# A change to a kernel

A Trainium2 kernel in raw Bass. Each change is traced through the code before it is run; then its result is given, and at the end why.

## The inputs

From the reference program:

~~~python
D_MODEL = 1024
BATCH = 1
SEQ = 1024
DEPTH = 1
D_MIX = D_MODEL
RET_HEADS = 4
RET_QK_DIM = 64
RET_V_DIM = 128
RET_QK = RET_HEADS * RET_QK_DIM
RET_WIDTH = RET_HEADS * RET_V_DIM
GDN_HEADS = 4
GDN_HEAD_DIM = 128
GDN_WIDTH = GDN_HEADS * GDN_HEAD_DIM
CONV_K = 4
CONV_CH = 3 * GDN_WIDTH
CHUNK = 128
ROPE_BASE = 10000.0
NORM_EPS = 1e-6
PEER_HEADS = 8
PEER_KEYS = 128
PEER_EXPERTS = PEER_KEYS * PEER_KEYS
PEER_QDIM = 256
PEER_HALF = PEER_QDIM // 2
PEER_TOPK = 16
PEER_BLOCK = 128
SPLITS = (RET_QK, RET_QK, RET_WIDTH, RET_WIDTH, GDN_WIDTH, GDN_WIDTH, GDN_WIDTH, GDN_WIDTH, GDN_HEADS, GDN_HEADS)
IN_COLS = sum(SPLITS)
kernel_name = 'hybrid_retention_gdn_peer'
_drawn_inputs = setup_inputs
def setup_inputs(seed: int = 0) -> dict:
    key = jax.random.key(seed)
    ks = jax.random.split(key, 16)
    f32 = jnp.float32
    def nrm(k, shape, scale):
        return jax.random.normal(k, shape, f32) * scale
    x = nrm(ks[0], (BATCH, SEQ, D_MODEL), 1.0)
    ln1_w = 1.0 + nrm(ks[1], (DEPTH, D_MODEL), 0.02)
    w_in = nrm(ks[2], (DEPTH, D_MODEL, IN_COLS), D_MODEL ** -0.5)
    ret_norm_w = 1.0 + nrm(ks[3], (DEPTH, RET_WIDTH), 0.02)
    conv_w = nrm(ks[4], (DEPTH, CONV_K, CONV_CH), CONV_K ** -0.5)
    A_log = jnp.log(jax.random.uniform(ks[5], (DEPTH, GDN_HEADS), f32, 1.0, 16.0))
    dt = jnp.exp(jax.random.uniform(ks[6], (DEPTH, GDN_HEADS), f32, np.log(1e-3), np.log(1e-1)))
    dt_bias = dt + jnp.log(-jnp.expm1(-dt))
    gdn_norm_w = 1.0 + nrm(ks[7], (DEPTH, GDN_HEAD_DIM), 0.02)
    w_out = nrm(ks[8], (DEPTH, D_MIX, D_MODEL), D_MIX ** -0.5)
    ln2_w = 1.0 + nrm(ks[9], (DEPTH, D_MODEL), 0.02)
    peer_wq = nrm(ks[10], (DEPTH, D_MODEL, PEER_HEADS * PEER_QDIM), D_MODEL ** -0.5)
    peer_keys = nrm(ks[11], (DEPTH, PEER_HEADS, 2, PEER_KEYS, PEER_HALF), PEER_HALF ** -0.5)
    peer_u = nrm(ks[12], (DEPTH, PEER_EXPERTS, D_MODEL), D_MODEL ** -0.5)
    peer_v = nrm(ks[13], (DEPTH, PEER_EXPERTS, D_MODEL), PEER_HEADS ** -0.5)
    lnf_w = 1.0 + nrm(ks[14], (D_MODEL,), 0.02)
    return {'x': x, 'ln1_w': ln1_w, 'w_in': w_in, 'ret_norm_w': ret_norm_w, 'conv_w': conv_w,
            'A_log': A_log, 'dt_bias': dt_bias, 'gdn_norm_w': gdn_norm_w, 'w_out': w_out,
            'ln2_w': ln2_w, 'peer_wq': peer_wq, 'peer_keys': peer_keys, 'peer_u': peer_u,
            'peer_v': peer_v, 'lnf_w': lnf_w}
def setup_inputs(seed=0):
    import zlib
    import numpy as np
    out = dict(_drawn_inputs(seed))
    spreads = {}
    factors = {'ret_norm_w': 43.566, 'gdn_norm_w': 40.732, 'lnf_w': 23.71, 'ln2_w': 17.854}
    for name, (base, spread) in spreads.items():
        noise = np.random.default_rng([zlib.crc32(name.encode()), seed]).standard_normal(out[name].shape)
        drawn = base * np.exp(spread * noise) if base else spread * noise
        out[name] = __import__('jax').numpy.asarray(drawn.astype(out[name].dtype))
    for name, factor in factors.items():
        out[name] = (out[name] * factor).astype(out[name].dtype)
    return out
~~~

## The kernel

This version passes the check below. Parts that the changes do not touch are left out, as marked.

~~~python
from contextlib import ExitStack
import concourse.bass as bass
import numpy as np
from concourse import mybir
ALU = mybir.AluOpType
ACT = mybir.ActivationFunctionType
AX = mybir.AxisListType.X
F32 = mybir.dt.float32
U32 = mybir.dt.uint32
P = 128
D = 1024
KT = D // P
SEQ = 1024
NCH = SEQ // P
H = 4
# ... lines 16 to 20 left out
PH, TOPK, KEYS = 8, 16, 128
# ... lines 22 to 30 left out
SLOW = {"E": 1, "kst": 2, "vb": 2, "weighed": 2, "NT": 3, "attn": 3}
# ... lines 32 to 54 left out
def uses_of(kind):
    joint, kind = kind.endswith("'"), kind.rstrip("'")
    def projection(name, event, m=1, i=0):
# ... lines 58 to 72 left out
    both = int(kind == "start")
# ... lines 74 to 80 left out
        for name, event in zip(LATE_NAMES, LATE_EVENTS):
# ... lines 82 to 90 left out
    mT0, mT1 = own(("mT0", "mT", 2, 0)), own(("mT1", "mT", 2, 1))
    outs, h2T = own(("out0", "x2", 2, 0), ("out1", "x2", 2, 1)), own(("h2T0", "h2T", 2, both), ("h2T1", "h2T", 2, 1))
# ... lines 93 to 121 left out
ALL_USES = [(n, *u) for n in range(NCH) for u in USES[key(n)]]
# ... lines 123 to 144 left out
class Chunk:
    def __init__(self, n):
        self.n, self.kind, self.pair = n, KIND[n], KIND[0:n].count("first")
        self.rows_loads = n + 1 - KIND[0:n + 1].count("second")
        self.set = int(self.kind == "second")
        self.joint = n in JOINT
        self.ahead = AHEAD[self.kind]
# ... lines 152 to 162 left out
    for what, n, last in STAGES:
# ... lines 164 to 187 left out
    for what, n, last in STAGES:
# ... lines 189 to 192 left out
            def turn():
                mark[0] += 1
                upto(first + (last - first) * sum(pieces[0:mark[0]]) / sum(pieces))
# ... lines 196 to 200 left out
def build(nc, x, w, w_ab, keysT, uv_tab, cols, rows, head_rows, tables, rope, qdec, small, out):
    with ExitStack() as ctx:
# ... lines 203 to 207 left out
        ident, causal, ones = (tab[:, i, :] for i in range(3))
# ... lines 209 to 211 left out
        ret_qdec = sb("ret_qdec", [2, P])
        smalls = sb("smalls", [10 + P // 4])
        stack = smalls[:, 10:]
        lnT = sb("lnT", [2, KT])
        conv_w = sb("conv_w", [12, 4])
        lnf_rows = sb("lnf_rows", [D // 2])
        headsb = sb("headsb", [2 * H])
        a_log, dt_bias = headsb[:, 0:H], headsb[:, H:2 * H]
        normw = sb("normw", [H + 1])
# ... lines 221 to 223 left out
        keys_sb = sb("keys_sb", [16, P])
        wbuf = [sb(f"wbuf{i}", [KT, WB]) for i in range(2)]
        acc = [sb(f"acc{i}", [D]) for i in range(2)]
        rowbuf = sb("rowbuf", [D])
        actT = sb("actT", [KT, P])
        actT_ahead = sb("actT_ahead", [KT, P])
# ... lines 230 to 245 left out
        conv = flat[:, 0:1536].rearrange("p (c t) -> p c t", t=P)
        norms = flat[:, 1536:2560].rearrange("p (c t) -> p c t", t=P)
# ... lines 248 to 255 left out
        NT, attnT, T, TT, Pm, kbe, vb, kbT = (half(i) for i in range(8))
# ... lines 257 to 260 left out
        picked = scores.rearrange("p a (b t) -> p (a b) t", t=TOPK)
# ... lines 262 to 267 left out
        piece = lambda i, k, dt=F32: area[:, i, 0:k * TOPK].bitcast(dt).rearrange("p (a b) -> p a b", b=TOPK)
        row = lambda i, dt=F32: area[:, i, :].bitcast(dt).rearrange("p (z s) -> p z s", z=2)
        top_v, top_if, best = piece(0, 16), piece(1, 16), piece(2, PH)
        sel, pos_f = row(3), row(4)
# ... lines 272 to 283 left out
        iota_f = sb("iota_f", [TOPK])
        st_later = sb("st_later", [5])
        bank = [ctx.enter_context(nc.psum_tensor(f"bank{i}", [P, 512], F32)) for i in range(BANKS + 2)]
# ... lines 287 to 296 left out
        for _, e, m, _, _ in USES["start"] + USES["alone"]:
            per_chunk[e] = m
        S = {e: sem(e) for e in per_chunk}
        chosen_rows, moved = sem("chosen_rows"), sem("moved")
        gate_in, gate_exp, routed, weighed = sem("gate_in"), sem("gate_exp"), sem("routed"), sem("weighed")
        full = sem("bank_full")
# ... lines 303 to 305 left out
        start_up, other_half = sem("start_up"), sem("other_half")
# ... lines 307 to 313 left out
        late_in, rope_loaded = sem("late_in"), sem("rope_loaded")
        N_FIRST, N_CONST, N_LATE = 2, 5, 4
        first_in = sem("first_in")
        def event(name, n, i=0):
            if name == "weighed":
                return weighed, chosen(n, i)
            if n in JOINT and name in TOGETHER:
                a = int(KIND[n] == "second")
                return S[name], (n - a) * per_chunk[name] + 2 * i + a + 1
            return S[name], n * per_chunk[name] + i + 1 - (name == "wT")
        def event_before(name, n):
            return S[name], n * per_chunk[name]
        def filled(eng, name, c):
            eng.wait_ge(full, PLACE[c.n, name] + 1)
            return bank_of[c.n, name]
# ... lines 329 to 351 left out
        def columns_of(n):
            return actT_ahead if later_of_two(n) else actT
# ... lines 354 to 369 left out
        def _(sp):
            sp.dma_start(rowbuf[:, :], x[0]).then_inc(x_loaded, 16)
            sp.dma_start(ident, tables[:, 0, :]).then_inc(first_in, 16)
            sp.dma_start(lnT[:, :, :], cols[:, 0:2 * KT].rearrange("p (z k) -> p z k", z=2)).then_inc(first_in, 16)
            loads = [0]
            def weights(blocks):
                for b in blocks:
# ... lines 377 to 380 left out
                    into, loaded = weight_home(k)
                    sp.dma_start(into, w[b]).then_inc(loaded, 16)
            weights(range(2))
            for dst, src in ((w_ab_sb[:, :, :], w_ab), (headsb[:, :], head_rows.partition_broadcast(P)),
                             (conv_w[:, :, :], cols[:, 2 * KT:2 * KT + 48].rearrange("p (c j) -> p c j", j=4)),
                             (tab[:, 1:, :], tables[:, 1:, :]), (normw[:, :], cols[:, 2 * KT + 48:])):
                sp.dma_start(dst, src).then_inc(const_in, 16)
            for n in range(NCH):
# ... lines 389 to 400 left out
                sp.dma_start(acc[n % 2][:, :], x[n]).then_inc(x2_loaded[n % 2], 16)
# ... lines 402 to 409 left out
        def _(pool):
            nc.gpsimd.iota(ids[0][:, 0, 0:TOPK], [[1, TOPK]], base=0, channel_multiplier=0).then_inc(start_up, 1)
            pool.wait_ge(start_up, 1)
            nc.gpsimd.tensor_copy(iota_f[:, :], ids[0][:, 0, 0:TOPK]).then_inc(start_up, 1)
# ... lines 414 to 429 left out
        def _(pe):
            pe.wait_ge(first_in, 16 * N_FIRST)
            mm, tr = nc.tensor.matmul, nc.tensor.transpose
# ... lines 433 to 454 left out
            def take_in_residual(n):
# ... lines 456 to 461 left out
                pe.wait_ge(*event("x2", n, 1))
# ... lines 463 to 483 left out
            def take(n, name):
                u = used[0]
                assert ALL_USES[u][:2] == (n, name), (ALL_USES[u], n, name)
                used[0] += 1
                able = [i for i, (_, e) in enumerate(queue) if e is None or e[1] != n or name not in HELD.get(e[0], ())]
                at_ = able[0]
                if name in EARLY_MIX:
                    at_ = min(able, key=lambda i: 0 if queue[i][1] is None else SLOW.get(queue[i][1][0], 0))
                free, freed = queue.pop(at_)
                if freed is not None:
                    pe.wait_ge(*event(*freed))
                _, _, taken, _, i, ahead = ALL_USES[u]
                queue.append((free, (taken, n + ahead, i)))
                bank_of[n, name] = free
                return free
            def given(ins):
                ins.then_inc(full, 1)
            def transposes(n, name, src, count):
                b = take(n, name)
                for i in range(count):
                    last = tr(b[:, P * i:P * i + P], src(i), ident)
                given(last)
            def weight_block():
                k = blk[0]
                blk[0] += 1
                at_, loaded = weight_home(k)
                pe.wait_ge(loaded, 16 * loads_of(BUFFER[k], k))
                return at_
            def project(n, name, product, sources, between, marks=("", "+")):
                banks = [take(n, name + mark) for mark, _ in zip(marks, sources)]
                for half_ in range(2):
                    wb = weight_block()
# ... lines 516 to 527 left out
            def cols_product(b, half_, wb, src):
                for i in range(2):
                    o = P * (2 * half_ + i)
                    for k in range(KT):
                        last = mm(b[:, o:o + P], wb[:, k, P * i:P * i + P], src[:, k, :],
                                  start=(k == 0), stop=(k == KT - 1))
                return last
            def by_head(n, name, lhs, rhs):
# ... lines 536 to 538 left out
                given(last)
            def all_rows(n, name, rhs):
                given(mm(take(n, name)[:, :], ones, rhs.rearrange("p h t -> p (h t)"), start=True, stop=True))
            def late_products():
                for i in range(4):
                    if i >= 2:
                        pe.wait_ge(*event(LATE_EVENTS[i - 2], 0))
                    for half_ in range(2):
                        wb = weight_block()
                        for k in range(KT):
                            last = mm(y_ps[i % 2][:, WB * half_:WB * half_ + WB], actT[:, k, :], wb[:, k, :],
                                      start=(k == 0), stop=(k == KT - 1))
                            if k == KT - 1:
                                last.then_inc(late_made if half_ else w_free, 1)
                            yield
                blocks = []
                for i in range(4):
                    if i % 2 == 0:
                        pe.wait_ge(*event(LATE_EVENTS[2 + i // 2], 0))
                    if i == 0:
                        pe.wait_ge(*event("mT", 0, 0))
                    blocks.append(weight_block())
                    for k in range(KT // 2):
                        out_product(blocks, i, k)
                        yield
                pe.wait_ge(*event("mT", 0, 1))
                for i in range(4):
                    for k in range(KT // 2, KT):
                        last = out_product(blocks, i, k)
                        if k == KT - 1:
                            last.then_inc(late_made if i % 2 else w_free, 1)
                        yield
            def out_product(blocks, i, k):
                return mm(y_ps[i // 2][:, WB * (i % 2):WB * (i % 2) + WB], actT_ahead[:, k, :], blocks[i][:, k, :],
                          start=(k == 0 and i % 2 == 0), stop=(k == KT - 1), skip_group_check=True)
            late = late_products()
            def scores_of(n, name, tiles, b=None):
                b = take(n, name) if b is None else b
                for i, t in enumerate(tiles):
                    last = mm(b[:, P * i:P * i + P], qT[:, t, :], keys_sb[:, t, :], start=True, stop=True)
                given(last)
            def joint_scores(n, j, b):
                pe.wait_ge(*event("qT", n, j))
                for i in range(4):
                    last = mm(b[:, P * i:P * i + P], queries(n, j)[:, i, :], keys_sb[:, 4 * j + i, :], start=True, stop=True)
                given(last)
# ... lines 585 to 605 left out
            def inputs(c, at):
# ... lines 607 to 610 left out
                for a in c.ahead:
                    pe.wait_ge(*event("x_norm", n + a))
                    rows_in = x_ahead if a else rowbuf
                    for j in range(2):
                        if n == 0 and j == 1:
                            pe.wait_ge(other_half, 1)
# ... lines 617 to 625 left out
                for a, src in zip(c.ahead, projected):
                    pe.wait_ge(*event("hT", n + a, 1))
# ... lines 628 to 641 left out
            def mix(c, dealt):
                n = c.n
                marks = [0]
                def turn():
                    dealt()
                    marks[0] += 1
                    if n == 0:
                        for _ in range(FILL.get(marks[0], 0)):
                            next(late)
# ... lines 651 to 655 left out
                pe.wait_ge(*event("silu_conv", n, 0))
                by_head(n, "kk", conv[:, 4:8, :], conv[:, 4:8, :])
                pe.wait_ge(*event("sq", n))
# ... lines 659 to 668 left out
                pe.wait_ge(*event("silu_conv", n, 2))
# ... lines 670 to 745 left out
                for h in range(H):
                    last = mm(b[:, P * h:P * h + P], TT[:, h, :], vb[:, h, :], start=True, stop=(n == 0))
                    if n > 0:
                        last = mm(b[:, P * h:P * h + P], wT[:, h, :], state_g[:, h, :], start=False, stop=True)
                given(last)
# ... lines 751 to 754 left out
                b = take(n, "gdn_out")
                for h in range(H):
                    if n > 0:
                        mm(b[:, P * h:P * h + P], qdT[:, h, :], state_g[:, h, :], start=True, stop=False)
                    last = mm(b[:, P * h:P * h + P], attnT[:, h, :], vnew[:, h, :], start=(n == 0), stop=True)
                given(last)
                by_head(n, "gdn_kv", kst, vnew)
                turn()
                pe.wait_ge(*event("mixed", n))
                if n == 0:
# ... lines 765 to 772 stand in the diff
                        mixed_transposes(j)
                    turn()
                    if key(n) == "first'":
                        return
                    pe.wait_ge(*event("mT", n, 1))
# ... lines 778 to 780 left out
                    for j in range(2):
                        project(n, f"out{j}", rows_product, [actT], turn)
                    turn()
                turn()
                for j in range(2):
                    pe.wait_ge(*event("x2", n, j))
# ... lines 787 to 803 stand in the diff
                turn()
                turn()
                for m, mark in ((n - 1, "-"), (n, "")):
                    for j in range(2):
                        pe.wait_ge(*event("x2", m, j))
                        transposes(n, f"h2T{j}" + mark, lambda i: acc[m % 2][:, P * (4 * j + i):P * (4 * j + i) + P], 4)
                    turn()
                pe.wait_ge(*event("h2T", n, 1))
                project(n, "q0", cols_product, [actT, actT_ahead], turn, ("-", ""))
                normed_rows(n, "-")
                next_joint_queries(n, 1, turn)
            def normed_rows(n, mark="", src=actT):
                for part in range(2):
                    b, t0 = take(n, f"rows{part}" + mark), 64 * part
                    for k in range(4):
                        for z in range(2):
                            last = mm(b[64 * z:64 * z + 64, P * k:P * k + P], src[:, 4 * z + k, t0:t0 + 64],
                                      ident, start=True, stop=True)
                    given(last)
            def to_quarters(n, g):
                a, z = GROUPS[n][g]
                mine, quads = slice(TOPK * a, TOPK * z), TOPK // 4 * (z - a)
# ... lines 826 to 831 left out
                for j in range(4):
                    into = free[:, 2 * quads * j:2 * quads * j + 2 * quads].rearrange("p (w k) -> p w k", w=2)
# ... lines 834 to 851 left out
            def route(n, move):
                waiting = [(SEARCH_END * z / PH + (-0.04 if n == 0 else 0.4 / length(n)), g) for g, (_, z) in enumerate(GROUPS[n])
                           ] if n >= 0 else []
                def at(f):
                    while waiting and waiting[0][0] <= f:
                        place, g = waiting.pop(0)
# ... lines 858 to 887 left out
        def _(act):
            A = nc.scalar.activation
            def peer_turn(step):
                if step < STEPS:
# ... lines 892 to 895 left out
                    for j in range(2):
                        made = A(gated[:, step % 2, j, :], stack, ACT.Copy,
                                 scale=gate[n % 2][:, 2 * half + j, quad:quad + 1])
# ... lines 899 to 901 left out
                    A(gelu[:, step % 2, :], dots[:, d0:d0 + 2], ACT.Gelu).then_inc(S["gelu"], 1)
# ... lines 903 to 906 left out
                    for j in range(2):
                        made = A(diag[:, (2 * step + j) % DIAGS, :], gated[:, step % 2, j, :], ACT.Copy,
                                 scale=gelu[:, step % 2, j:j + 1])
# ... lines 910 to 917 left out
            def spread_out(n, part, i):
# ... lines 919 to 922 left out
                A(h2[part][:, j, 512 * z:512 * z + 512], bank_of[n, f"rep{4 * part + i}"][:, :], ACT.Copy).then_inc(S["rep"], 1)
            def finish(n, part):
# ... lines 925 to 927 left out
                A(y_half[:, :], sums[n][part][:, :], ACT.Square, scale=D ** -0.5, accum_out=st[:, 58:59]).then_inc(S["yss"], 1)
            def root_of_half(n, part):
                act.wait_ge(*event("y_sum", n, part))
                A(st[:, 60:61], st[:, 59:60], ACT.Sqrt, bias=eps_col[:, 0:1]).then_inc(S["sqrt_y"], 1)
# ... lines 932 to 936 left out
                        act.dma_start(out[n][t0:t0 + 32, 512 * z:512 * z + 512], y_half[o:o + 32, :]).then_inc(y_stored[part], 16)
            upto = Stream(peer_turn)
            def heads(ap):
                return ap[:, :].rearrange("p (h t) -> p h t", t=P)
            def put(name, use, dst, c, f=ACT.Copy, **kw):
                A(dst, heads(filled(act, use, c)), f, **kw).then_inc(S[name], 1)
            def columns(name, use, dst, scale, c):
                b = filled(act, use, c)
                for i in range(4):
                    last = A(dst(i), b[:, P * i:P * i + P], ACT.Copy, scale=scale(i))
                last.then_inc(S[name], 1)
            def inputs(c, at):
                n, ahead = c.n, c.ahead
                at(0.14 * lead(n))
                if n == 0:
                    act.wait_ge(start_up, 3)
                    A(st[:, 84:85], eps_col[:, 0:1], ACT.Sqrt)
                mine = slice(0, D // 2 if n == 0 else D)
                junk = actT[:, :, :].rearrange("p k t -> p (k t)")
                for a in ahead:
# ... lines 957 to 961 left out
                    A(junk, x_ahead if a else rowbuf[:, :], ACT.Square, accum_out=st[:, 61 * a:61 * a + 1]
# ... lines 963 to 981 left out
                if n == 0:
                    act.wait_ge(const_in, 16 * N_CONST)
                    A(exp_a[:, :], a_log, ACT.Exp).then_inc(start_up, 1)
                def gates_in():
                    for a in ahead:
                        A(ab[a][:, :, :].rearrange("p a h -> p (a h)"), filled(act, "ab" + "+" * a, c)[:, 0:2 * H], ACT.Copy
# ... lines 988 to 992 left out
                def take_in(name, use, sets, f=ACT.Copy):
                    done[0] += 1
                    for a in ahead:
                        ready = done[0] - (0.25 if len(ahead) > 1 and a == 0 else 0)
                        at(first + (1 - first) * min(1, (ready + 0.15) / 7))
                        put(name, use + "+" * a, sets[a], c, f)
                follows(act, "conv_done", n)
                for j, use in ((1, "gk"), (0, "gq"), (2, "gv")):
                    take_in(f"conv_in{j}", use, [x_[:, 4 * j:4 * j + 4, 3:P + 3] for x_ in conv_in])
# ... lines 1002 to 1011 stand in the diff
                follows(act, "ret_state", n)
                take_in("vr_in", "rv", [x_[:, :, :] for x_ in v_r])
                follows(act, "ret_mixed", n)
# ... lines 1015 to 1020 stand in the diff
                act.wait_ge(late_made, i + 1)
                A(into, heads(y_ps[i % 2]), ACT.Copy if i < 2 else ACT.Silu).then_inc(S[LATE_EVENTS[i]], 1)
            def softplus(c):
                act.wait_ge(*event("ab_in", c.n))
                act.wait_ge(*event("sp_in", c.n))
                A(st[:, 8:12], st[:, 4:8], ACT.Exp)
                A(st[:, 12:16], ab[c.set][:, 1, :], ACT.Exp, scale=-1.0).then_inc(S["exp_ab"], 1)
                act.wait_ge(*event("exp_ab", c.n))
# ... lines 1029 to 1037 stand in the diff
                    act.wait_ge(*event("kk_sums", n))
                    A(st[:, root][:, H:2 * H], st[:, 88:92], ACT.Sqrt, bias=eps_col[:, 0:1]).then_inc(S["norm_in"], 1)
                def decays():
                    act.wait_ge(*event("diff", n))
                    A(cmask[:, :, :], cmask[:, :, :], ACT.Exp)
                    A(st[:, 36:44], st[:, 44:52], ACT.Exp).then_inc(S["exp_diff"], 1)
                    put("E", "gc_row", expg[:, :, :], c, ACT.Exp)
# ... lines 1045 to 1062 stand in the diff
                    decays()
                turn()
                turn()
                turn()
# ... lines 1067 to 1070 left out
                for i in range(1, LEVELS):
# ... lines 1072 to 1074 left out
                        late_in_(i // 2)
                    turn()
                    if i == 3 + later:
                        act.wait_ge(*event("ret_out_ready", n))
# ... lines 1079 to 1088 stand in the diff
                    late_in_(3)
                turn()
                put("vnew", "vnew", vnew[:, :, :], c)
                if n == 0:
                    A(st[:, 84:85], eps_col[:, 0:1], ACT.Sqrt)
                turn()
                b = filled(act, "gdn_out", c)
                for h in range(H):
                    last = A(qdT[:, h, :], b[:, P * h:P * h + P], ACT.Square, scale=st[:, of_q][:, h:h + 1],
                             accum_out=st[:, 52 + h:53 + h])
                last.then_inc(S["gdn_ss"], 1)
# ... lines 1100 to 1108 stand in the diff
                if c.joint:
                    joint_norms_and_queries(c, turn)
                    return
                for _ in range(5 if n == 0 else 6):
                    turn()
                for j in range(2 if n > 0 else 1):
                    columns("h2T", f"h2T{j}", lambda i: actT[:, 4 * j + i, :],
                            lambda i: lnT[:, 1, 4 * j + i:4 * j + i + 1], c)
                turn()
                sum_of, root_of, _ = second_norm(n)
                act.wait_ge(*event("x2", n, 1))
                A(rowbuf[:, :], acc[n % 2][:, :], ACT.Square, accum_out=sum_of).then_inc(S["ss2"], 1)
                act.wait_ge(*event("ss2", n))
                A(root_of, sum_of, ACT.Sqrt, bias=eps_col[:, 0:1], scale=1.0 / D).then_inc(S["sqrt2"], 1)
                if n == 0:
                    act.wait_ge(late_in, 16 * N_LATE)
                turn()
                turn()
                turn()
                if n == 0:
                    two(c, "first_q", "q0a", qT[:, 0:2, :])
                    act.wait_ge(*event("rstd2", 0))
                    two(c, "first_s", "s0a", scores[:, 0:2, :], second_norm(0)[2][:, 0:1])
# ... lines 1132 to 1139 left out
            def joint_norms_and_queries(c, turn):
# ... lines 1141 to 1148 left out
                for m in (n - 1, n):
                    sum_of, root_of, _ = second_norm(m)
                    if m == n:
                        act.wait_ge(*event("ss2", n - 1))
                    act.wait_ge(*event("x2", m, 1))
                    A(rowbuf[:, :], acc[m % 2][:, :], ACT.Square, accum_out=sum_of).then_inc(S["ss2"], 1)
                for m in (n - 1, n):
                    sum_of, root_of, _ = second_norm(m)
                    act.wait_ge(*event("ss2", m))
                    A(root_of, sum_of, ACT.Sqrt, bias=eps_col[:, 0:1], scale=1.0 / D).then_inc(S["sqrt2"], 1)
# ... lines 1159 to 1174 left out
            def two(c, name, use, dst, scale=1.0):
                A(dst, heads(filled(act, use, c))[:, 0:2, :], ACT.Copy, scale=scale).then_inc(S[name], 1)
# ... lines 1177 to 1179 left out
            def normed_rows(c, n, mark=""):
                for part in range(2):
# ... lines 1182 to 1184 left out
                    A(hrows[:, part, :], b[:, :], ACT.Copy, scale=second_norm(n)[2][:, 1 + part:2 + part]).then_inc(S["hrows"], 1)
            def gates(n, g):
                act.wait_ge(gate_in, chosen(n, g))
                some = slice(*GROUPS[n][g])
                A(best[:, some, :], best[:, some, :], ACT.Exp).then_inc(gate_exp, 1)
            def route(n, move):
# ... lines 1191 to 1193 left out
                def at(f):
                    while waiting and waiting[0][0] <= f:
                        place, g = waiting.pop(0)
# ... lines 1197 to 1248 left out
        def _(dve):
# ... lines 1250 to 1259 left out
            def peer_turn(step, j):
                n, turn = divmod(step, TURNS)
                half, quad = divmod(turn, QUADS)
                if step < STEPS:
# ... lines 1264 to 1269 left out
                    V.tensor_tensor_reduce(out=u, in0=u, in1=h2[half][:, j, :], scale=1.0, scalar=0.0, op0=ALU.mult,
                                           op1=ALU.add, accum_out=dots[:, i % DOTS:i % DOTS + 1]).then_inc(u_used, 1)
                if QUADS < step < STEPS and quad in (FINISH + 1, ROOT + 1) and j == 1:
                    (finish if quad == FINISH + 1 else scale)(*divmod(2 * n + half - 1, 2))
            def finish(n, part):
# ... lines 1275 to 1281 left out
                V.tensor_tensor(st[:, 59:60], st[:, 58:59], st[:, 59:60], ALU.add).then_inc(S["y_sum"], 1)
            def scale(n, part):
# ... lines 1284 to 1286 left out
                V.scalar_tensor_tensor(y_half[:, :], sums[n][part][:, :], st[:, 57:58], lnf_rows[:, :], ALU.mult, ALU.mult
                                       ).then_inc(S["y_out"], 1)
            upto = Stream(peer_turn, 2, lambda step: step >= STEPS or step < chosen_turns[0])
            def link(ins):
                links[0] += 1
                ins.then_inc(mix_chain, 1)
                dve.wait_ge(mix_chain, links[0])
            def heads(ap):
                return ap[:, :].rearrange("p (h t) -> p h t", t=P)
            def by_head(ap, k=P):
# ... lines 1297 to 1307 stand in the diff
                V.reciprocal(factor[:, 0:1], root_of)
                for j in range(2):
                    for q in range(2):
                        last = V.reciprocal(factor[64 * q:64 * q + 64, 1 + j:2 + j], root_of[64 * j:64 * j + 64, :])
                last.then_inc(S["rstd2"], 1)
            def joint_sums(c, turn):
                turn()
                for j in range(2):
                    for _ in range(4):
                        turn()
                    for m, mark in ((c.n - 1, "-"), (c.n, "")):
                        x2 = acc[m % 2][:, 512 * j:512 * j + 512]
                        dve.wait_ge(x2_loaded[m % 2], 16 * (m // 2) + 16)
                        V.tensor_tensor(x2, filled(dve, f"out{j}" + mark, c)[:, :], x2, ALU.add).then_inc(S["x2"], 1)
                for _ in range(5):
# ... lines 1323 to 1327 left out
            def mix(c, turn):
# ... lines 1329 to 1335 left out
                def convolve(part):
                    dve.wait_ge(*event(f"conv_in{part}", n))
                    for j in range(4):
                        for i in range(4 * part, 4 * part + 4):
                            src, dst = conv_in[c.set][:, i, j:j + P], conv[:, i, :]
# ... lines 1341 to 1346 left out
                    V.tensor_copy(there[:, 4 * part:4 * part + 4, 0:3], here[:, 4 * part:4 * part + 4, P:P + 3]
                                  ).then_inc(S["conv_done"], 1)
# ... lines 1349 to 1359 left out
                def log_decays():
# ... lines 1361 to 1366 left out
                    V.tensor_tensor(st[:, 48:52], heads(b)[:, :, P - 1], st[:, 44:48], ALU.subtract).then_inc(S["diff"], 1)
# ... lines 1368 to 1384 left out
                V.tensor_tensor(TT[:, :, :], each_head(ident), by_head(st[:, 52:56]), ALU.mult).then_inc(S["beta_k"], 1)
# ... lines 1386 to 1395 left out
                V.tensor_tensor(kbe[:, :, :], heads(b), by_head(st[:, 36:40]), ALU.mult).then_inc(S["kbe"], 1)
                V.tensor_tensor(kst[:, :, :], heads(b), by_head(st[:, 40:44]), ALU.mult).then_inc(S["kst"], 1)
# ... lines 1398 to 1400 left out
                V.tensor_tensor(NT[:, :, :], heads(filled(dve, "kk", c)), kbT[:, :, :], ALU.mult).then_inc(S["NT"], 1)
                dve.wait_ge(*event("NT", n))
                link(V.tensor_tensor(TT[:, :, :], NT[:, :, :], each_head(level_mask[0]), ALU.mult))
                V.tensor_tensor(TT[:, :, :], each_head(ident), TT[:, :, :], ALU.subtract).then_inc(S["T_init"], 1)
# ... lines 1405 to 1413 left out
                def ret_rotations():
                    if n == 0:
                        dve.wait_ge(late_in, 16 * N_LATE)
# ... lines 1417 to 1475 left out
                V.tensor_copy(T[:, :, :], heads(filled(dve, "T1", c))).then_inc(S["inv_TT"], 1)
                turn()
                for i in range(1, LEVELS - 1):
                    V.tensor_tensor(Pm[:, :, :], heads(filled(dve, f"P{i}", c)), each_head(level_mask[i]), ALU.mult
# ... lines 1480 to 1483 left out
                    V.tensor_tensor(T[:, :, :], T[:, :, :], heads(filled(dve, f"Q{i}", c)), ALU.subtract
                                    ).then_inc(S["inv_T"], 1)
                    V.tensor_tensor(TT[:, :, :], TT[:, :, :], heads(filled(dve, f"R{i}", c)), ALU.subtract
# ... lines 1487 to 1489 left out
                V.tensor_copy(Pm[64:128, :, 0:64], heads(filled(dve, f"P{i}", c))[64:128, :, 0:64]).then_inc(S["inv_P"], 1)
                turn()
                corner = TT[0:64, :, 64:128]
# ... lines 1493 to 1498 stand in the diff
                b2 = filled(dve, "gdn_kv", c)
                for h in range(H):
                    last = V.scalar_tensor_tensor(state_g[:, h, :], state_g[:, h, :], st[:, 80 + h:81 + h],
                                                  b2[:, P * h:P * h + P], ALU.mult, ALU.add)
# ... lines 1503 to 1505 left out
                link(V.reciprocal(st[:, 28:32], st[:, 32:36]))
                link(V.tensor_tensor(st[:, 28:32], st[:, 28:32], st[:, of_q], ALU.mult))
                for h in range(H):
                    last = V.scalar_tensor_tensor(rowbuf[:, 512 + P * h:512 + P * h + P], b[:, P * h:P * h + P],
# ... lines 1510 to 1515 stand in the diff
                    return
                if c.joint:
                    joint_sums(c, turn)
                    return
                x2 = acc[n % 2]
# ... lines 1521 to 1523 left out
                for j in range(2):
# ... lines 1525 to 1529 left out
                    else:
                        made = filled(dve, f"out{j}", c)
                    V.tensor_tensor(x2[:, 512 * j:512 * j + 512], made[:, :],
# ... lines 1533 to 1539 stand in the diff
                for _ in range(3):
                    turn()
            def route(n, at):
                ahead = Chunk(n + 1).ahead if n + 1 < NCH else ()
# ... lines 1544 to 1546 left out
                        V.reciprocal(st[:, 61 * a + 2:61 * a + 3], st[:, 61 * a + 1:61 * a + 2]).then_inc(S["rstd1"], 1)
                if n < 0:
                    reciprocals()
                    other = slice(D // 2, D)
# ... lines 1551 to 1557 stand in the diff
                def piece(cost):
                    cost *= len(some) / 4
                    costs[0] += cost
                    before, here = costs[0] - cost, costs[0]
                    at(SEARCH_END * here / (2 * costs[1]))
                    if before < early * 2 * costs[1] <= here:
                        reciprocals()
                def top16(tiles, src, vals, index, cost):
                    for o in (0, 8):
                        for t in tiles:
                            last = V.max(vals(t)[:, o:o + 8], src(t))
                        link(last)
                        piece(cost)
                        for t in tiles:
                            last = V.max_index(index(t)[:, o:o + 8], vals(t)[:, o:o + 8], src(t))
# ... lines 1573 to 1581 left out
                for g, (a, z) in enumerate(GROUPS[n]):
# ... lines 1583 to 1587 left out
                    some, nh = range(a, z), z - a
                    halves, mine, here4 = slice(2 * a, 2 * z), slice(TOPK * a, TOPK * z), slice(52, 52 + nh)
# ... lines 1590 to 1597 left out
                    for a0, a1, width, at_ in ((0, 4, TOPK, 0), (4, TOPK, 4, 4 * TOPK)):
                        last = V.tensor_tensor(
                            cands[:, 0:nh, at_:at_ + (a1 - a0) * width].rearrange("p h (a b) -> p h a b", b=width),
                            pairs[:, :, 0, a0:a1].unsqueeze(3).broadcast_to([P, nh, a1 - a0, width]),
                            pairs[:, :, 1, 0:width].unsqueeze(2).broadcast_to([P, nh, a1 - a0, width]), ALU.add)
                    link(last)
                    piece(2)
                    top16(some, lambda t: cands[:, t - a, 0:CANDS], lambda t: best[:, t, :],
                          lambda t: pos[:, TOPK * t:TOPK * t + TOPK], 1.9)
                    link(V.tensor_copy(st[:, here4], best[:, heads4, 0]))
                    V.tensor_tensor(best[:, heads4, :], best[:, heads4, :], by_head(st[:, here4], TOPK), ALU.subtract
                                    ).then_inc(gate_in, 1)
                    V.tensor_scalar(pos2[:, 0, mine], pos[:, mine], 4, None, ALU.logical_shift_right)
                    V.tensor_scalar(pos2[:, 1, mine], pos[:, mine], 2, None, ALU.logical_shift_right)
                    link(V.tensor_copy(flat_pos[:, mine], pos[:, mine]))
                    link(V.tensor_copy(pos_f[:, :, mine], pos2[:, :, mine]))
                    link(V.scalar_tensor_tensor(pos_f[:, 0, mine], pos_f[:, 1, mine], -12.0, pos_f[:, 0, mine],
                                                ALU.add, ALU.max))
                    link(V.tensor_scalar(pos_f[:, 1, mine], pos_f[:, 0, mine], 4.0, 48.0, ALU.mult, ALU.add))
                    link(V.scalar_tensor_tensor(pos_f[:, 1, mine], pos_f[:, 0, mine], 16.0, pos_f[:, 1, mine],
# ... lines 1618 to 1624 stand in the diff
                        index = top_if[:, halves, :].rearrange("p (h z) k -> p h z k", z=2)[:, :, part, :]
                        link(V.tensor_tensor(by_slot, by_slot, index.unsqueeze(2).broadcast_to([P, nh, TOPK, TOPK]), ALU.mult))
                        piece(3)
                        link(V.tensor_reduce(sel[:, part, mine], pk, AX, ALU.add))
                        piece(1.5)
                    link(V.scalar_tensor_tensor(sel[:, 0, mine], sel[:, 0, mine], float(KEYS), sel[:, 1, mine], ALU.mult, ALU.add))
                    dve.wait_ge(gate_exp, chosen(n, g))
                    link(V.tensor_reduce(st[:, here4], best[:, heads4, :], AX, ALU.add))
                    link(V.reciprocal(st[:, here4], st[:, here4]))
                    V.tensor_tensor(sel[:, 1, mine].rearrange("p (h k) -> p h k", k=TOPK), best[:, heads4, :],
                                    by_head(st[:, here4], TOPK), ALU.mult).then_inc(chosen_rows, 1)
                    dve.wait_ge(chosen_rows, chosen(n, g))
                    piece(2)
# ... lines 1638 to 1659 left out
def shape_tables():
# ... lines 1661 to 1678 left out
    qdec = np.exp(lg[of][:, :, None] * (i + 1.0)[None, None, :]).astype(np.float32)
    small = np.concatenate([np.exp(lg[None, :] * (P - 1.0 - i)[:, None]) * 64 ** -0.5, np.exp(lg[of] * P), here], 1)
    small = np.concatenate([small, np.tile(np.eye(P // 4), (4, 1))], 1)
    return tables, rope, qdec, np.ascontiguousarray(small, np.float32)
def kernel(**inputs):
# ... lines 1684 to 1696 left out
    tables, rope, qdec, small = shape_tables()
    arrays = {
# ... lines 1699 to 1701 left out
        "rows": np.repeat(np.tile(a["lnf_w"].reshape(2, D // 2), (2, 1)), P // 4, axis=0), "head_rows": head_rows,
# ... lines 1703 to 1711 left out
~~~

## The check

Each version is built for the chip and then run in the instruction-level simulator with its race detector on. The run must end, and the outputs must be finite and agree with the reference within bounds. A version can fail by a data race, a semaphore race, a deadlock, NaN or inf, wrong values, a read of memory that it has not written, or a refusal by the build. The simulator fills memory that was never written with NaN and refuses most reads of bytes that still belong to an earlier tile.

## Change 1, to the kernel above

~~~diff
--- before.py
+++ after.py
@@ -765,8 +765,11 @@
                     mixed_transposes(1)
                     for _ in range(OUT_BLOCKS * KT // 2):
                         next(late)
-                    for _ in range(5):
-                        turn()
+                        if _ == 11:
+                            pe.wait_ge(*event("x2", n, 0))
+                            transposes(n, "h2T0", lambda i: acc[0][:, P * i:P * i + P], 4)
+                    first_query_block(turn)
+                    return
                 else:
                     pe.wait_ge(*event("ret_mixed", n))
                     for j in range(2):
@@ -787,17 +790,33 @@
                     transposes(n, f"h2T{j}", lambda i: acc[n % 2][:, P * (4 * j + i):P * (4 * j + i) + P], 4)
                 turn()
                 pe.wait_ge(*event("h2T", n, 1))
-                if n == 0:
-                    pe.wait_ge(late_in, 16 * N_LATE)
-                if n == 0:
-                    given(cols_product(take(n, "q0a"), 0, weight_block(), actT))
-                    pe.wait_ge(*event("first_q", n))
-                    scores_of(n, "s0a", (0, 1))
-                    for _ in range(4):
-                        turn()
-                    return
                 project(n, "q0", cols_product, [actT], turn)
                 next_queries(n, 1, turn)
+            def first_query_block(turn):
+                for _ in range(7):
+                    turn()
+                b, wb = take(0, "h2T1"), weight_block()
+                q = take(0, "q0a")
+                def quarter(i, k0):
+                    for k in range(k0, k0 + KT // 2):
+                        last = mm(q[:, P * i:P * i + P], wb[:, k, P * i:P * i + P], actT[:, k, :],
+                                  start=(k == 0 and i == 0), stop=(k == KT - 1), skip_group_check=True)
+                    return last
+                pe.wait_ge(*event("h2T", 0, 0))
+                quarter(0, 0)
+                pe.wait_ge(*event("x2", 0, 1))
+                for i in range(4):
+                    last = tr(b[:, P * i:P * i + P], acc[0][:, P * (4 + i):P * (4 + i) + P], ident)
+                given(last)
+                quarter(1, 0)
+                pe.wait_ge(*event("h2T", 0, 1))
+                quarter(0, 4)
+                given(quarter(1, 4))
+                pe.wait_ge(late_in, 16 * N_LATE)
+                pe.wait_ge(*event("first_q", 0))
+                scores_of(0, "s0a", (0, 1))
+                for _ in range(4):
+                    turn()
             def out_and_first_queries(n, turn):
                 for j in range(2):
                     project(n, f"out{j}", rows_product, [actT, actT_ahead], turn, ("-", ""))
@@ -1002,10 +1021,14 @@
                     if n == 0 and use == "gk":
                         gates_in()
                         softplus(c)
+                        conv_silu(0, 1, 0)
+                    if n == 0 and use == "gq":
+                        for dst, src in ((ret_qdec[:, :, :], qdec), (smalls[:, :], small),
+                                         (keys_sb[:, :, :], keysT), (lnf_rows[:, :], rows)):
+                            act.dma_start(dst, src).then_inc(late_in, 16)
+                        conv_silu(0, 0, 1)
+                        squares_of_q(0)
                 if c.kind == "start":
-                    for dst, src in ((ret_qdec[:, :, :], qdec), (smalls[:, :], small),
-                                     (keys_sb[:, :, :], keysT), (lnf_rows[:, :], rows)):
-                        act.dma_start(dst, src).then_inc(late_in, 16)
                     return
                 follows(act, "ret_qd", n)
                 take_in("qk_in", "rqk", [x_[:, :, :, :].rearrange("p (a h) z d -> p a (h z d)", a=4) for x_ in qk_r])
@@ -1015,6 +1038,12 @@
                 take_in("gR_in", "rg", [x_[:, :, :] for x_ in gate_r], ACT.Silu)
                 follows(act, "mixed", n)
                 take_in("gG_in", "gz", [x_[:, :, :] for x_ in gate_g], ACT.Silu)
+            def conv_silu(n, j, place):
+                act.wait_ge(*event("conv_done", n, place))
+                A(conv[:, 4 * j:4 * j + 4, :], conv[:, 4 * j:4 * j + 4, :], ACT.Silu).then_inc(S["silu_conv"], 1)
+            def squares_of_q(n):
+                act.wait_ge(*event("silu_conv", n, 1))
+                A(norms[:, 0:4, :], conv[:, 0:4, :], ACT.Square).then_inc(S["sq"], 1)
             def late_in_(i):
                 into = (qk_r[0][:, :, :, :].rearrange("p (a h) z d -> p a (h z d)", a=4), v_r[0][:, :, :],
                         gate_r[0][:, :, :], gate_g[0][:, :, :])[i]
@@ -1029,9 +1058,6 @@
                 A(st[:, 16:20], st[:, 8:12], ACT.Ln, bias=1.0).then_inc(S["ln_ab"], 1)
             def mix(c, turn):
                 n = c.n
-                def conv_silu(j, place):
-                    act.wait_ge(*event("conv_done", n, place))
-                    A(conv[:, 4 * j:4 * j + 4, :], conv[:, 4 * j:4 * j + 4, :], ACT.Silu).then_inc(S["silu_conv"], 1)
                 def roots():
                     b = filled(act, "ss", c)
                     A(st[:, root][:, 0:H], b[:, 0:H], ACT.Sqrt, bias=eps_col[:, 1:2], scale=float(DV))
@@ -1045,18 +1071,19 @@
                 if n > 0:
                     softplus(c)
                 turn()
-                conv_silu(1, 0)
-                turn()
-                conv_silu(0, 1)
-                act.wait_ge(*event("silu_conv", n, 1))
-                A(norms[:, 0:4, :], conv[:, 0:4, :], ACT.Square).then_inc(S["sq"], 1)
+                if n > 0:
+                    conv_silu(n, 1, 0)
+                turn()
+                if n > 0:
+                    conv_silu(n, 0, 1)
+                    squares_of_q(n)
                 turn()
                 if n == 0:
                     roots()
                     decays()
-                    conv_silu(2, 2)
+                    conv_silu(n, 2, 2)
                 else:
-                    conv_silu(2, 2)
+                    conv_silu(n, 2, 2)
                     roots()
                 turn()
                 if n > 0:
@@ -1079,10 +1106,8 @@
                         A(st[:, 28:32], mv[:, :, 1], ACT.Sqrt, bias=eps_col[:, 0:1]).then_inc(S["sqrt_ret"], 1)
                     turn()
                 def mixed_in(j):
-                    columns("mT", f"mT{j}", lambda i: (actT_ahead if n == 0 else columns_of(n))[:, 4 * j + i, :],
+                    columns("mT", f"mT{j}", lambda i: columns_of(n)[:, 4 * j + i, :],
                             lambda i: normw[:, H * j + i * (1 - j):H * j + i * (1 - j) + 1], c)
-                if n == 0:
-                    mixed_in(0)
                 if n > 0:
                     put("wT", "wT", wT[:, :, :], c, scale=-1.0)
                 if n == 0:
@@ -1100,9 +1125,8 @@
                 act.wait_ge(*event("gdn_ss", n))
                 A(st[:, 32:36], st[:, 52:56], ACT.Sqrt, bias=eps_col[:, 0:1], scale=1.0 / DV).then_inc(S["sqrt_gdn"], 1)
                 turn()
-                for j in range(2):
-                    if n > 0 or j == 1:
-                        mixed_in(j)
+                for j in range(2 if n > 0 else 0):
+                    mixed_in(j)
                 if key(n) == "first'":
                     turn()
                     return
@@ -1297,11 +1321,9 @@
                 return ap.unsqueeze(2).broadcast_to([P, ap.shape[1], k])
             def each_head(ap):
                 return ap.unsqueeze(1).broadcast_to([P, H, P])
-            def half_columns(z, use, name):
+            def four_columns(use, name, into, factors):
                 b = filled(dve, use, Chunk(0))
-                for i in range(4):
-                    last = V.tensor_scalar(actT[:, 4 + i, :], b[:, P * i:P * i + P], lnT[:, z, 4 + i:5 + i], None, ALU.mult)
-                last.then_inc(S[name], 1)
+                V.tensor_tensor(into, heads(b), factors.unsqueeze(2).broadcast_to([P, 4, P]), ALU.mult).then_inc(S[name], 1)
             def second_factors(n):
                 _, root_of, factor = second_norm(n)
                 dve.wait_ge(*event("sqrt2", n))
@@ -1493,6 +1515,8 @@
                 V.tensor_tensor(corner, corner, heads(filled(dve, f"R{i}", c))[0:64, :, 64:128], ALU.subtract
                                 ).then_inc(S["inv_TT"], 1)
                 turn()
+                if n == 0:
+                    four_columns("mT0", "mT", actT_ahead[:, 0:4, :], normw[:, 0:4])
                 turn()
                 turn()
                 b = filled(dve, "gdn_out", c)
@@ -1510,6 +1534,8 @@
                                                   st[:, 28 + h:29 + h], gate_g[c.set][:, h, :], ALU.mult, ALU.mult)
                 last.then_inc(S["gdn_norm"], 1)
                 V.tensor_copy(st[:, 3:4], st[:, 28:29]).then_inc(S["mixed"], 1)
+                if n == 0:
+                    four_columns("mT1", "mT", actT_ahead[:, 4:8, :], normw[:, 4:5].broadcast_to([P, 4]))
                 turn()
                 turn()
                 if key(n) == "first'":
@@ -1533,7 +1559,7 @@
                                     x2[:, 512 * j:512 * j + 512], ALU.add).then_inc(S["x2"], 1)
                 turn()
                 if n == 0:
-                    half_columns(1, "h2T1", "h2T")
+                    four_columns("h2T1", "h2T", actT[:, 4:8, :], lnT[:, 1, 4:8])
                 turn()
                 turn()
                 second_factors(n)
@@ -1551,7 +1577,7 @@
                     dve.wait_ge(*event("rstd1", 0))
                     V.tensor_scalar(rowbuf[:, other], rowbuf[:, other], st[:, 2:3], None, ALU.mult).then_inc(other_half, 1)
                     dve.wait_ge(first_in, 16 * N_FIRST)
-                    half_columns(0, "xT1", "hT")
+                    four_columns("xT1", "hT", actT[:, 4:8, :], lnT[:, 0, 4:8])
                     return
                 costs, some = [0, 37.9], [0]
                 early = 0.22 * lead(n + 1) if n > 0 else 0.37
@@ -1618,7 +1644,15 @@
                                                 ALU.mult, ALU.min))
                     link(V.tensor_tensor(pos_f[:, 1, mine], flat_pos[:, mine], pos_f[:, 1, mine], ALU.subtract))
                     piece(2)
-                    for part in range(2):
+                    if nh == 1:
+                        pk = kbT[:, :, :].rearrange("p h t -> p (h t)").rearrange("p (z s k) -> p z s k", z=2, k=TOPK)
+                        link(V.tensor_tensor(pk, pos_f[:, :, mine].unsqueeze(3).broadcast_to([P, 2, TOPK, TOPK]),
+                                             iota_f[:, :].unsqueeze(1).unsqueeze(1).broadcast_to([P, 2, TOPK, TOPK]), ALU.is_equal))
+                        link(V.tensor_tensor(pk, pk, top_if[:, halves, :].unsqueeze(2).broadcast_to([P, 2, TOPK, TOPK]), ALU.mult))
+                        piece(5)
+                        link(V.tensor_reduce(sel[:, :, mine], pk, AX, ALU.add))
+                        piece(4)
+                    for part in range(2 if nh > 1 else 0):
                         pk = (second_picked if later_of_two(n) else picked)[:, mine, :]
                         link(V.tensor_tensor(pk, by_head(pos_f[:, part, mine], TOPK), iota_all, ALU.is_equal))
                         by_slot = pk.rearrange("p (h s) k -> p h s k", s=TOPK)
~~~

### Trace

1. Hunks in diff order.
   - PE mix(0): `h2T0` transposes move inside the late loop at `_ == 11`. Five turns go, and `first_query_block` is called before a return.
   - PE: the old `q0a` block is replaced. `first_query_block` has 7 turns, takes of `h2T1` and `q0a`, quarter products, and a later `late_in` wait.
   - ACT inputs: `conv_silu(0, 1, 0)` follows `gk`. The four `late_in` DMAs, `conv_silu(0, 0, 1)` and `squares_of_q(0)` follow `gq`. The helpers are lifted out of `mix`.
   - ACT mix: those calls are guarded by `n > 0`, and `mixed_in` is dropped for n=0.
   - DVE: `four_columns` replaces `half_columns` (`xT1`, `h2T1`) and takes over `mT0` and `mT1` of chunk 0.
   - DVE route: for `nh == 1`, both parts are done at once in `kbT`.

2. Late loop. The remaining yields are i=0..3 with k=4..7, 16 in all. `_`=0..3 is i=0, 4..7 is i=1 (`late_made` at `_`=7), 8..11 is i=2, 12..15 is i=3. At `_`=11 `y_ps[0]` is complete and `late_made` stands at 4+1=5, with only i=3 left. Does `pe.wait_ge(*event("x2", 0, 0))` need i=3? The first x2 half adds `y_ps[0]`; its wait line is left out. The separate increments at i=1 and i=3 match one wait per half. `y_ps[1]` is still being written while DVE reads `y_ps[0]`, which is another bank, so no collision arises. The transposes read `acc[0][:, 0:512]` while DVE's second add writes 512:1024, which is disjoint.

3. Turns on PE. Old: 5, one before the x2 waits, one after, then 4, making 11. New: 7 + 4 = 11. `take` asserts the order `h2T0`, `h2T1`, `q0a`, which the new code keeps.

4. Could `take(0, "q0a")`, now ahead of the h2T waits, ask for a bank whose release follows those waits? `bank` has `BANKS + 2` entries, and PSUM has 8 banks, so the queue is at most 6. Uses a full queue earlier are around `gdn_out` and `gdn_kv`, whose readers ran before `mixed`. Only a very short queue would return the `h2T0` bank. `h2T0` carries i = `both` = 1 for the start kind, so its release asks for both h2T increments, which is conservative.

5. `pe.wait_ge(*event("h2T", 0, 0))` is `S["h2T"] >= 1`. ACT adds one for `h2T0` and DVE adds one for `h2T1`. Could DVE's come first? DVE waits in `filled(dve, "h2T1")`, and `given(last)` for that bank is issued on PE after this wait has passed. So the first increment is ACT's. Value 2 then means both.

6. Accumulation in `q0a`: `quarter(0,0)` has start at k=0, i=0 and clears the bank's bits. `quarter(1,0)` has start False on columns 128:256, whose bits are clear, so it overwrites. `quarter(0,4)` and `quarter(1,4)` find set bits and add. The Trainium skill's PSUM page gives exactly this idiom: `first_mm` only on the first matmul, later groups on disjoint columns. The transposes between them go to bank `b`, not `q`. Columns and weights equal the old `cols_product` with half_=0.

7. `actT` under the quarters: k 0..3 are written by ACT, closed by h2T ≥ 1; k 4..7 by DVE, closed by h2T ≥ 2. Do ACT's writes overtake PE reads of `actT`? The late products that read `actT` are the first 64, earlier on PE than the `h2T0` transposes that ACT waits for, and matmuls complete in program order. In chunk 0 `keys_sb` is read only in `scores_of`, after the moved `late_in` wait.

8. `conv_silu(0, 1, 0)` inside ACT inputs: it waits for `conv_done` place 0, which needs `conv_in1` from `gk`, already taken in. `softplus` precedes it, so DVE's decay chain has its `ln_ab`. `conv_silu(0, 0, 1)` needs `conv_in0`, taken in from `gq` just before. Would DVE need `gv` before its second convolution? Only `convolve(2)` waits for `conv_in2`. Formerly too both silus preceded ACT's `decays()`, so neither convolution hangs on `exp_diff`. PE can go on past `gv` without ACT draining it as long as a bank is free, and the older ones (`xT0`, `xT1`) are. `sq` still waits for silu_conv ≥ 2. The silu count on one engine keeps the order 1, 0, 2. The moved DMAs fill dedicated tensors, and their count is still 4×16.

9. mT. Values: chunk 0's two increments now come from DVE, chunk 1's from ACT. ACT's chunk 1 increment follows a PE fill issued after PE's own `mT(0,1)` wait, so no wait can be met by the wrong one. Factors: old index H*j + i*(1-j) gives 0..3, then 4 four times; new `normw[:, 0:4]` and `normw[:, 4:5].broadcast_to([P, 4])` agree. `normw` arrives under `const_in`, as does `conv_w`, which DVE has used by then. Each instruction has one PSUM input and one SBUF input, writes SBUF, and has shape [P, 4, 128], which is legal.

10. Deadlock question at `mT0`: DVE now produces it after the last `inv_TT`, whereas ACT could produce it without waiting for that one. PE's late generator waits for `mT(0,0)` before the first out product. If `FILL` placed that product before the last `R` matmul, PE and DVE would block each other. `FILL` and the place of `mixed_transposes(0)` are left out. The 64 earlier late products need ACT's `late_in_(0)` and `late_in_(1)`, i=0 of the out products needs `late_in_(2)`, which ACT issues at i=5 of its level loop, and i=2 of the out products needs `late_in_(3)`, which ACT issues after its level loop. That points to out products near the end of the inverse. The other direction closes: ACT's old `mixed_in(0)` stood before `vnew`, so the `mT0` fill depends neither on `vnew` nor on DVE's `gdn_out` work.

11. `mT1` on DVE comes after `mixed` is incremented. PE transposes after `mixed`, so DVE waits for something already enabled. x2 comes later.

12. Route with `nh == 1`: `kbT` is 4·128 = 512 floats = 2·16·16. `pos_f[:, :, mine]` is [P,2,16]; compare, multiply by `top_if[:, halves, :]` as [z, k], and reduce to [P,2,16] into `sel[:, :, mine]`: the same values as the two-part loop. Every step is linked. Costs: 5+4 = 9 against 2·(3+1.5) = 9, so 37.9 holds. Is `kbT` live? The printed mix reads it last in `NT`, a DVE instruction earlier in program order with later links. Whether `half(7)` shares bytes with `qT` or other routing data is in left-out lines.

13. `four_columns("xT1", ...)` reads `lnT[:, 0, 4:8]` after the `first_in` wait; `h2T1` uses row 1. Both equal the old per-tile scales.

14. Weighing: no printed line fails. The riskiest are the `kbT` scratch and the later `mT0`; neither is refuted by printed code. The riskiest new wait, h2T ≥ 1, is closed by `given(last)` for `h2T1` standing after it. The forecast is a pass, with a deadlock or a race over `kbT` as the remaining doubt.

Verdict before the run: it passes the check (chance of passing: 72 in 100).

### Result

The version passed the check. It also gave the right result on a Trainium2 chip.

## Why change 1 passed

A near version failed with a data race:

~~~text
PsumBankConflict: PSUM bank conflict (core 0): Activation READ(bank0) and the earlier DVE READ(bank0) both use PSUM bank 0, partitions 0-31, and nothing orders them: the earlier instruction is DVE instruction #149 and engine Activation is only synchronized with DVE instructions through #146.
[cut]
~~~

From that version to this one (the hunks that bear on the fault; 2 others are left out):

~~~diff
--- before.py
+++ after.py
@@ -558,5 +558,4 @@
                     if i == 0:
                         pe.wait_ge(*event("mT", 0, 0))
-                        pe.wait_ge(other_half, 2)
                     blocks.append(weight_block())
                     for k in range(KT // 2):
@@ -564,5 +563,4 @@
                         yield
                 pe.wait_ge(*event("mT", 0, 1))
-                pe.wait_ge(other_half, 3)
                 for i in range(4):
                     for k in range(KT // 2, KT):
@@ -813,5 +811,4 @@
                 quarter(1, 0)
                 pe.wait_ge(*event("h2T", 0, 1))
-                pe.wait_ge(other_half, 4)
                 quarter(0, 4)
                 given(quarter(1, 4))
@@ -963,7 +960,7 @@
             def put(name, use, dst, c, f=ACT.Copy, **kw):
                 A(dst, heads(filled(act, use, c)), f, **kw).then_inc(S[name], 1)
-            def columns(name, use, dst, scale, c, mine=range(4)):
+            def columns(name, use, dst, scale, c):
                 b = filled(act, use, c)
-                for i in mine:
+                for i in range(4):
                     last = A(dst(i), b[:, P * i:P * i + P], ACT.Copy, scale=scale(i))
                 last.then_inc(S[name], 1)
@@ -1110,8 +1107,6 @@
                     turn()
                 def mixed_in(j):
-                    columns("mT", f"mT{j}", lambda i: (actT_ahead if n == 0 else columns_of(n))[:, 4 * j + i, :],
-                            lambda i: normw[:, H * j + i * (1 - j):H * j + i * (1 - j) + 1], c, range(2 if n == 0 else 4))
-                if n == 0:
-                    mixed_in(0)
+                    columns("mT", f"mT{j}", lambda i: columns_of(n)[:, 4 * j + i, :],
+                            lambda i: normw[:, H * j + i * (1 - j):H * j + i * (1 - j) + 1], c)
                 if n > 0:
                     put("wT", "wT", wT[:, :, :], c, scale=-1.0)
@@ -1131,7 +1126,6 @@
                 A(st[:, 32:36], st[:, 52:56], ACT.Sqrt, bias=eps_col[:, 0:1], scale=1.0 / DV).then_inc(S["sqrt_gdn"], 1)
                 turn()
-                for j in range(2):
-                    if n > 0 or j == 1:
-                        mixed_in(j)
+                for j in range(2 if n > 0 else 0):
+                    mixed_in(j)
                 if key(n) == "first'":
                     turn()
@@ -1147,9 +1141,4 @@
                 turn()
                 sum_of, root_of, _ = second_norm(n)
-                if n == 0:
-                    b = filled(act, "h2T1", c)
-                    for i in (2, 3):
-                        last = A(actT[:, 4 + i, :], b[:, P * i:P * i + P], ACT.Copy, scale=lnT[:, 1, 4 + i:5 + i])
-                    last.then_inc(other_half, 1)
                 act.wait_ge(*event("x2", n, 1))
                 A(rowbuf[:, :], acc[n % 2][:, :], ACT.Square, accum_out=sum_of).then_inc(S["ss2"], 1)
@@ -1333,15 +1322,7 @@
             def each_head(ap):
                 return ap.unsqueeze(1).broadcast_to([P, H, P])
-            def mixed_columns(j):
-                b = filled(dve, f"mT{j}", Chunk(0))
-                for i in (2, 3):
-                    at_ = H * j + i * (1 - j)
-                    last = V.tensor_scalar(actT_ahead[:, 4 * j + i, :], b[:, P * i:P * i + P], normw[:, at_:at_ + 1], None, ALU.mult)
-                last.then_inc(other_half, 1)
-            def half_columns(z, use, name, mine):
+            def four_columns(use, name, into, factors):
                 b = filled(dve, use, Chunk(0))
-                for i in mine:
-                    last = V.tensor_scalar(actT[:, 4 + i, :], b[:, P * i:P * i + P], lnT[:, z, 4 + i:5 + i], None, ALU.mult)
-                last.then_inc(S[name], 1)
+                V.tensor_tensor(into, heads(b), factors.unsqueeze(2).broadcast_to([P, 4, P]), ALU.mult).then_inc(S[name], 1)
             def second_factors(n):
                 _, root_of, factor = second_norm(n)
@@ -1536,5 +1517,5 @@
                 turn()
                 if n == 0:
-                    mixed_columns(0)
+                    four_columns("mT0", "mT", actT_ahead[:, 0:4, :], normw[:, 0:4])
                 turn()
                 turn()
@@ -1555,5 +1536,5 @@
                 V.tensor_copy(st[:, 3:4], st[:, 28:29]).then_inc(S["mixed"], 1)
                 if n == 0:
-                    mixed_columns(1)
+                    four_columns("mT1", "mT", actT_ahead[:, 4:8, :], normw[:, 4:5].broadcast_to([P, 4]))
                 turn()
                 turn()
@@ -1579,5 +1560,5 @@
                 turn()
                 if n == 0:
-                    half_columns(1, "h2T1", "h2T", range(2))
+                    four_columns("h2T1", "h2T", actT[:, 4:8, :], lnT[:, 1, 4:8])
                 turn()
                 turn()
~~~

The easiest break was draining one PSUM bank with two engines. The rule comes from the message and from the Trainium skill's PSUM page, and they agree: ScalarE and VectorE reading the same bank and quadrant with no order between them collide, even on disjoint columns.

Here each of these banks of chunk 0 has one reader: `mT0` and `mT1`, which the change moves to DVE, and `h2T1`, which DVE drained before. `V.tensor_tensor(into, heads(b), ...)` in `four_columns` takes all four column blocks on DVE. `for j in range(2 if n > 0 else 0):` keeps ACT out of both mT banks, and ACT's `for j in range(2 if n > 0 else 1):` leaves it only `h2T0`.

The near version split each bank. ACT's `columns(..., range(2 if n == 0 else 4))` read blocks 0 and 1 of mT while `mixed_columns` read 2 and 3 on DVE. `h2T1` was shared the other way round. Both readers waited only for the fill. The added `pe.wait_ge(other_half, 2)`, `3` and `4` ordered PE behind the two readers, never one reader behind the other.

The message shows just that: an Activation read of bank0 after DVE instruction #149, with ACT synchronized only through #146. It does not name the tile; one of the three split banks is likely.

The trace in hindsight. The forecast was right. Step 9 came nearest to the deciding fact: chunk 0's mT increments "now come from DVE". It checked counts, factors and operand legality, but never asked whether one engine alone reads each bank; step 2 raised bank collision only for `y_ps`. The counts recheck: 16 remaining yields with `late_made` at 5 after `_`=7, 11 turns before and after, 64 earlier products, 512 floats, cost 9 against 9.

Steps 2, 4, 10 and 12 leaned on left-out lines (the x2 wait, the queue length, `FILL`, what shares bytes with `kbT`). For the runs made, the pass settles the mT0 deadlock doubt and the `kbT` doubt in the simulator; on the chip it shows a right result. No second fault was named.

To carry over. When a change moves or splits the draining of a PSUM bank between ScalarE and VectorE, list every reader of that bank and quadrant and find the wait that orders each pair; disjoint columns, or a wait on TensorE for both, do not order the two readers.
